# A change to a kernel

A Trainium2 kernel in raw Bass. Each change is traced through the code before it is run; then its result is given, and at the end why.

## The inputs

From the reference program:

~~~python
D_MODEL = 1024
BATCH = 1
SEQ = 512
DEPTH = 1
HEAD_DIM = 64
N_HEADS_NSA = 8
N_KV_NSA = 2
GROUP_NSA = N_HEADS_NSA // N_KV_NSA
N_HEADS_FOX = 8
MIX_WIDTH = (N_HEADS_NSA + N_HEADS_FOX) * HEAD_DIM
NSA_Q_W = N_HEADS_NSA * HEAD_DIM
NSA_KV_W = N_KV_NSA * HEAD_DIM
FOX_W = N_HEADS_FOX * HEAD_DIM
PROJ_SIZES = (NSA_Q_W, NSA_KV_W, NSA_KV_W, NSA_KV_W, NSA_KV_W, NSA_KV_W, NSA_KV_W,
              3 * N_HEADS_NSA, FOX_W, FOX_W, FOX_W, N_HEADS_FOX)
IN_WIDTH = sum(PROJ_SIZES)
D_FF = 2816
D_PLE = 256
ROPE_THETA = 500000.0
ROT_DIM = HEAD_DIM // 4
CMP_BLOCK = 32
CMP_STRIDE = 16
CMP_HIDDEN = 256
SEL_BLOCK = 64
SEL_TOPK = 16
WINDOW = 512
NSA_Q_BLOCK = 32
FOX_Q_BLOCK = 128
FORCED_SCORE = 1e6
EPS = 1e-6
NEG = -1e30
N_META = 16
HGRN_HEADS = 8
HGRN_EXPAND = 128
HGRN_FDIM = HGRN_HEADS * HGRN_EXPAND
HGRN_VDIM = D_MODEL
HGRN_HEAD_V = HGRN_VDIM // HGRN_HEADS
CONV_DIM = D_MODEL
CONV_WIDTH = 3
FFN_CONV_WIDTH = 3
CHUNK = 64
IN_TOTAL = sum(IN_SIZES)
def setup_inputs(seed=0):
    out = dict(first_inputs(seed))
    for name, value in second_inputs(seed + 1).items():
        if name != "x":
            out[name + "_2"] = value
    return out
def setup_inputs(seed=0):
    import zlib
    import numpy as np
    out = dict(_drawn_inputs(seed))
    spreads = {}
    factors = {'q_norm_nsa': 2.757,
     'k_norm_cmp': 3.819,
     'k_norm_slc': 5.796,
     'k_norm_win': 6.628,
     'cmp_pos_k': 8.0,
     'cmp_pos_v': 3.469,
     'ffn2_norm': 3.491,
     'ple_gate_norm': 6.872,
     'ple_norm': 2.844,
     'lb_param_2': 8.0,
     'attn_norm_w_2': 4.246,
     'hgrn_norm_w_2': 61.747,
     'ffn_norm_w_2': 26.692,
     'ffn_conv_b_2': 40.075,
     'final_norm_w_2': 7.79}
    for name, (base, spread) in spreads.items():
        noise = np.random.default_rng([zlib.crc32(name.encode()), seed]).standard_normal(out[name].shape)
        drawn = base * np.exp(spread * noise) if base else spread * noise
        out[name] = jnp.asarray(drawn.astype(out[name].dtype))
    for name, factor in factors.items():
        out[name] = (out[name] * factor).astype(out[name].dtype)
    return out
~~~

## The kernel

This version passes the check below. Parts that the changes do not touch are left out, as marked.

~~~python
from contextlib import ExitStack
import concourse.bass as bass
from concourse import mybir
F32 = mybir.dt.float32
F32R = mybir.dt.float32r
BF16 = mybir.dt.bfloat16
U8 = mybir.dt.uint8
ACT = mybir.ActivationFunctionType
ALU = mybir.AluOpType
AX_X = mybir.AxisListType.X
P = 128
D = 1024
KD = D // P
S = 512
M = 16
T = M + S
TT = S // P
F = 2816
FT = F // P
HD = 64
NH = 8
NKV = 2
# ... lines 23 to 36 left out
U_QA, U_KC, U_VC, U_KS, U_VS, U_KW, U_VW, U_QF, U_KF, U_VF = 0, 4, 5, 6, 7, 8, 9, 10, 14, 18
U_N = 22
# ... lines 39 to 56 left out
ROWS = [
    [("ffn1_norm", 8), ("mix_norm", 8), ("ffn2_norm", 8), ("ple_gate_norm", 8), ("ple_norm", 8),
     ("out_norm_nsa", 4), ("out_norm_fox", 4), ("attn_norm_w_2", 8), ("ffn_norm_w_2", 8),
     ("ffn_conv_b_2", 22), ("hgrn_norm_w_2", 1)],
    [("conv_w_2", 24), ("ffn_conv_w_2", 66), ("lb_param_2", 16)],
    [("cmp_pos_k", 16), ("cmp_pos_v", 16), ("final_norm_w_2", 8)],
]
HEAD_ROWS = ["q_norm_nsa", "k_norm_slc", "k_norm_win", "q_norm_fox", "k_norm_fox", "k_norm_cmp"]
NROWS = [sum(n for _, n in r) for r in ROWS]
NROWS[2] += len(HEAD_ROWS)
def column(name, c=0):
    for t, rows in enumerate(ROWS):
        at = 0
        for n, k in rows:
            if n == name:
                return t, at + c
            at += k
        if t == 2:
            return t, at + HEAD_ROWS.index(name)
    raise KeyError(name)
def raw_count(u):
    return 16 * (u // 2 + 1) + (32 if u >= GATE_UNIT and u % 2 == GATE_UNIT % 2 else 0)
def used_count(u):
    return 1 + 2 * (u + 1) + 6 * sum(u >= w for w in (W_DN1 + 10, W_DN2 + 10, W_PLP, W_DN3 + 10))
CMP, FOX = 2, 3
BRANCHES = (0, 1, FOX)
BLOCKS = (0, 3, 1, 2)
STEPS = [step for n in range(NH) for step in [(n, 0, CMP)] + [(n, i, b) for i in BLOCKS for b in BRANCHES]]
# ... lines 85 to 92 stand in the diff
    return 5 + n % 2
def slot(s):
    n, i, b = STEPS[s]
    return len(BRANCHES) * i + BRANCHES.index(b)
def tile0(first):
    return used_count(first - 1) if first else 1
SMALL = 5
SLOTS = [(lv, g) for lv in range(-1, LEVELS) for g in range(2)]
SLOT_AT = {3 + 7 * k // 5: step for k, step in enumerate(SLOTS)}
SCORES_AT = 31
HALVES = 32
META_LEVELS = range(-1, 4)
def slot_count(lv, g):
    return 2 * (lv + 1) + g + 1
def copy_count(lv, g):
    return 2 * (lv - SMALL) + g + 1
def meta_updates(lv):
    return 1 if lv < 0 else 3 if 2 << lv < M else 1
def level_updates():
    n, ready, decayed, meta = 0, {}, {}, {}
    for lv, g in SLOTS:
        n += 2 if 0 <= lv < LEVELS - 1 else 1
        ready[lv, g] = n
        if 0 <= lv < LEVELS - 1:
            n += 1
            decayed[lv, g] = n
        if g == 0 and lv - 2 in META_LEVELS:
            n += meta_updates(lv - 2)
# ... lines 121 to 131 left out
def build(nc, a, out):
    ctx = ExitStack()
    with ctx:
# ... lines 135 to 141 left out
        def at(name, shape, off, dt=F32):
            return nc.alloc_sbuf_tensor_at(name, shape, dt, offset=base + off)
# ... lines 144 to 149 left out
        XN = area(2 * KD * T * 4)
        xh = at("xh", [P, KD, T], XN, F32R)
        xl = at("xl", [P, KD, T], XN + KD * T * 4, F32R)
# ... lines 153 to 170 left out
        cols = sb("cols", [P, 3, P])
        ones1 = sb("ones1", [P, 1])
        epsc = sb("epsc", [P, 1])
        warm = sb("warm", [P, 4])
        negones = sb("negones", [FL0 + NH, P])
        headsel = sb("headsel", [FL0 + NH, NH])
        forget_b = sb("forget_b", [FL0 + NH, 1])
        rbs = sb("rbs", [P, T])
        std = sb("std", [P, 112])
        rstd = sb("rstd", [P, 112])
        lb = sb("lb", [P, 2, 8])
        lbt = sb("lbt", [P, 4, 8])
        ttm = sb("ttm", [P, 2, VH, 8])
        decay8 = sb("decay8", [P, VH])
        Vm = sb("Vm", [P, 2, P])
        AR = area(2 * FT * S * 4)
        act_h = at("act_h", [P, FT, S], AR, F32R)
        act_l = at("act_l", [P, FT, S], AR + FT * S * 4, F32R)
        x_tok = at("x_tok", [P, TT, D], AR)
        meta_tok = at("meta_tok", [M, D], AR + 16384)
        rows_t = at("rows_t", [P, 3, P], AR + 20480)
        levels_f = at("levels_f", [P, 6, 32], AR + 22528)
        causal_f = at("causal_f", [P, P], AR + 26624)
        cmpneg_f = at("cmpneg_f", [P, TT, 32], AR + 27136)
        uT = at("uT", [P, U_N, S], AR)
        R2 = AR + U_N * S * 4
        w1 = at("w1", [P, 2, 16, CH], R2)
        blk = at("blk", [P, 2, 16, NKV, 32], R2 + 32768)
# ... lines 199 to 205 stand in the diff
        kcsq = at("kcsq", [P, 64], R2 + 42240)
        kcr = at("kcr", [P, 64], R2 + 42496)
        vcmp = at("vcmp", [P, NKV, TT, HD], AR + U_KS * S * 4)
        cstat = sb("cstat", [P, 4, 2 * TT])
        gsig = at("gsig", [P, TT, 24], R2 + 43264)
        w2 = at("w2", [P, 2, 2, HD], R2 + 43776)
        stat = at("stat", [P, 4, 12], R2 + 44800)
        otok = at("otok", [P, TT, D], XN + 4096)
        qs = at("qs", [P, 2, S], AR + U_KC * S * 4, F32R)
        FOX_SLOT = (W_OUT1 + 1) % 2
        kfox = whi[:, FOX_SLOT, :].rearrange("p (e x s) -> p e x s", e=2, x=2)
        qfox = wlo[:, FOX_SLOT, 0:2 * S].rearrange("p (e s) -> p e s", e=2)
# ... lines 218 to 224 stand in the diff
        mixl = at("mixl", [P, KD, T], AR + KD * T * 4, F32R)
        plxh = at("plxh", [P, KD, T], AR + 45056, F32R)
        plxl = at("plxl", [P, KD, T], AR + 45056 + KD * T * 4, F32R)
        out2h = at("out2h", [P, KD, T], AR + 16896, F32R)
        out2l = at("out2l", [P, KD, T], AR, F32R)
        rbsq = at("rbsq", [P, T], TMP + 3 * T * 4)
        gateT = at("gateT", [P, KD, S], AR)
        eT = at("eT", [P, KD, T], XN + KD * T * 4)
        p_tok = at("p_tok", [P, TT, DP], COS)
        p_h = at("p_h", [P, 2, S], COS, F32R)
        p_l = at("p_l", [P, 2, S], XN, F32R)
        LEFT = AR + 71168
        Q = at("Q", [P, VH, T], AR)
        YB = at("YB", [P, KD, T], AR)
        Fg = at("Fg", [P, VH, T], AR + 16896)
        V = at("V", [P, TT + 1, D], AR + 50688)
        GA = at("GA", [P, KD, T], AR + 33792)
        K = at("K", [P, VH, T], AR + 50688)
        A32 = at("A32", [P, VH, TT, 32], AR + 50688 + 16896)
        Ad = at("Ad", [P, VH, S], AR + 73728)
        Am = sb("Am", [M, VH, M])
        Amx = at("Amx", [P, 2, S], COS)
        vmeta = [at("vmeta0", [M, UC], HEADONES), at("vmeta1", [M, UC], LEFT)]
        x_meta = at("x_meta", [P, KD, 48], LEFT + 1024, F32R)
        Tev = at("Tev", [P, 4224], AR + 16896)
        Tod = at("Tod", [P, 4 * T], TMP)
        hs = at("hs", [P, VH, T], XN)
        hsqs = at("hsqs", [P, VH, T], XN + KD * T * 4)
        hgain = at("hgain", [P, KD, S], XN)
        y_tok = at("y_tok", [P, TT, D], AR + 4096)
        assert place["end"] <= SLAB, place["end"]
        ps = ctx.enter_context(nc.psum_tensor("ps", [P, 8, 512], F32))
# ... lines 257 to 326 left out
        v_ready = sem("v_ready")
# ... lines 328 to 339 left out
        score_done = sem("score_done")
# ... lines 341 to 344 left out
        vcmp_ready = sem("vcmp_ready")
        exp_done = sem("exp_done")
        trans_done = sem("trans_done")
        ptev_done = sem("ptev_done")
        pv_done = sem("pv_done")
        o_step = sem("o_step")
        o_done = sem("o_done")
# ... lines 352 to 440 left out
        def _(sp):
# ... lines 442 to 459 left out
            for name in HEAD_ROWS:
                for half in range(2):
                    sp.dma_start(rows_t[r:r + 1, 2, half * HD:(half + 1) * HD], a[name]).then_inc(rows_in, 16)
# ... lines 463 to 465 left out
            def constants_in():
# ... lines 467 to 472 left out
                const(forget_b[FL0:FL0 + NH, :], a["b_forget"].rearrange("a n -> n a"))
# ... lines 474 to 518 left out
            for c0, c1, col0 in ((0, FL0, GA_C), (FL0, FL0 + NH, FL_C), (FL0 + NH, P, 0)):
# ... lines 520 to 554 left out
        def _(pool):
# ... lines 556 to 587 left out
            def k_lo_of(n, half, src, hi_part, lo_part, ready=k_hi, done=k_lo):
                for e in range(2):
                    pool.wait_ge(ready, n + 2)
                    nc.gpsimd.tensor_tensor(lo_part[e * HD:(e + 1) * HD], src, hi_part[half * HD:(half + 1) * HD].bitcast(F32),
                                            ALU.subtract).then_inc(done, 1)
                    pool.wait_ge(done, n + e + 1)
            def q_lo_of(n, q, u, ready, done):
                e = n % 2
                d, other = slice(e * HD, (e + 1) * HD), slice((1 - e) * HD, (2 - e) * HD)
                pool.wait_ge(ready, n + 1)
                nc.gpsimd.tensor_tensor(q[other, e, :], uT[d, u + n // 2, :], q[d, e, :].bitcast(F32), ALU.subtract).then_inc(done, 1)
                pool.wait_ge(done, n + 1)
            def fox_lo_of(n):
                e = n % 2
                q_lo_of(n, qfox, U_QF, fox_q_hi, fox_q_lo)
                if n:
                    pool.wait_ge(fox_k_lo, 2)
                    k_lo_of(2 * n, e, uT[e * HD:(e + 1) * HD, U_KF + n // 2, :], kfox[:, e, 0, :], kfox[:, e, 1, :], fox_k_hi, fox_k_lo)
            def keys_lo(g):
                for n, (b, t, of) in enumerate(NSA_KEYS):
                    if of == g:
                        k_lo_of(2 * n, g, uT[g * HD:(g + 1) * HD, t, :], ksel[:, g, b, 0, :], ksel[:, g, b, 1, :])
            pool.wait_ge(lo_ready, W_OUT1 - 2)
            keys_lo(0)
            lo(W_OUT1 - 2, W_OUT1 % 2)
            pool.wait_ge(lo_ready, W_OUT1 - 1)
            keys_lo(1)
            lo(W_OUT1 - 1, 1 - W_OUT1 % 2)
            pool.wait_ge(lo_ready, W_OUT1)
            for n in range(2):
                q_lo_of(n, qs, U_QA, q_hi, q_lo)
            lo(W_OUT1, W_OUT1 % 2)
            pool.wait_ge(lo_ready, W_OUT1 + 1)
# ... lines 621 to 627 stand in the diff
            nc.gpsimd.memset(A32[:], 0.0).then_inc(a32_zero, 1)
            nc.gpsimd.memset(Ad[:, 0:HG, :], 0.0).then_inc(az, 1)
            lo(W_IN2 + 3, (W_IN2 + 3) % 2)
            nc.gpsimd.memset(Ad[:, HG:VH, :], 0.0).then_inc(az, 1)
            lo_run(W_IN2 + 4, W_END)
        @block.scalar
        def _(act):
            def hi(u, slot, landed, used=None, n=UNIT):
                act.wait_ge(raw_in[slot], landed)
                if used is not None:
                    act.wait_ge(tiles_done, used)
                nc.scalar.activation(whi[:, slot, 0:n], raw[:, slot, 0:n], ACT.Copy).then_inc(hi_ready, 1)
            def hi_at(first, off, i):
                u = first + off
                hi(u + 2 * i, u % 2, raw_count(u) + 16 * i, tile0(first) + 2 * (off - 1) + 4 * i)
            def hi_one(u, n=UNIT):
                if u < W_END:
                    hi(u, u % 2, raw_count(u), used_count(u - 2) if u >= 2 else None, n)
            def square_of(m, n, src, c0, total=3):
                if n > total:
                    act.wait_ge(sq_added, (KD - 1) * m + n - total)
                nc.scalar.activation(tmp[:, n % total if n else total, c0:T], src, ACT.Square).then_inc(sq_ready, 1)
            def root(m, first, at_=0):
                act.wait_ge(ssq_done, m + 1)
                nc.scalar.activation(std[:, at_ + first:at_ + 5], ps[:, SSQ, at_ + first:at_ + 5], ACT.Sqrt, bias=epsc[:, 0:1],
                                     scale=1.0 / D).then_inc(std_ready, 1)
            def rounded(w, n, dst, gain, c0):
                act.wait_ge(h_ready, KD * w + n + 1)
# ... lines 656 to 751 left out
            def head_std(n):
# ... lines 753 to 755 left out
                nc.scalar.activation(tmp[:, 1, 0:S], ps[:, SUM_BANK, :], ACT.Sqrt, bias=epsc[:, 0:1], scale=1.0 / HD).then_inc(ustd, 1)
            def windows(t, kind):
                for par in range(2):
                    for g in range(NKV):
                        s0 = uT[g * HD:(g + 1) * HD, t, par:par + 1]
                        win = bass.AP(tensor=s0.tensor, offset=s0.offset, ap=[s0.ap[0], [2, CB // 2], [CS, NC]])
                        nc.scalar.activation(blk[par * HD:(par + 1) * HD, kind, :, g, 0:NC], win, ACT.Copy).then_inc(blk_cp, 1)
            def keys_hi(g):
                for b, t, of in NSA_KEYS:
                    for e in range(2):
                        if of == g:
                            nc.scalar.activation(ksel[e * HD:(e + 1) * HD, g, b, 0, :], uT[g * HD:(g + 1) * HD, t, :], ACT.Copy).then_inc(k_hi, 1)
            def values(n):
                act.wait_ge(vtr, n + 1)
                nc.scalar.activation(vtok[:, :, n * P:(n + 1) * P], ps[:, turn_bank(n), :].rearrange("p (i d) -> p i d", i=TT),
                                     ACT.Copy).then_inc(v_ready, 1)
            def fox_values(b):
                act.wait_ge(tiles_done, tile0(W_IN1) + 12 + 8 + b + 1)
                for i in range(2 * (b % 2), 2 * (b % 2) + 2):
                    nc.scalar.activation(vtok[:, i, 2 * P + b // 2 * UC:2 * P + (b // 2 + 1) * UC], ps[:, b, i % 2 * UC:(i % 2 + 1) * UC],
                                         ACT.Copy, scale=rstd[:, 1 + i:2 + i]).then_inc(vf_ready, 1)
            def stage_q(n):
                d = slice(n % 2 * HD, (n % 2 + 1) * HD)
                nc.scalar.activation(qs[d, n % 2, :], uT[d, U_QA + n // 2, :], ACT.Copy).then_inc(q_hi, 1)
            def stage_fox_q(n):
                d = slice(n % 2 * HD, (n % 2 + 1) * HD)
# ... lines 782 to 825 left out
            for n in range(2):
                for mt in range(2):
                    c0 = HID0 + HD * (2 * n + mt)
# ... lines 829 to 841 left out
            nc.scalar.activation(kcr[:], ps[:, SMALL_BANK, HID0 + 192:HID0 + 256], ACT.Sqrt, bias=epsc[:, 0:1], scale=1.0 / HD).then_inc(cmp_sq, 1)
            head_std(12)
            head_square_of(13)
            values(0)
            hi_one(W_OUT1)
            head_std(13)
            fox_values(0)
            fox_values(1)
            for n in range(2):
                stage_q(n)
            act.wait_ge(vcmp_zero, 1)
            for i in range(TT):
                r = slice(32 * i, 32 * i + 32)
                nc.scalar.activation(vcmp[r, :, i, :], ps[r, SMALL_BANK, HID0 + 64:HID0 + 192].rearrange("p (g d) -> p g d", g=NKV),
                                     ACT.Copy).then_inc(vcmp_ready, 1)
            nc.scalar.activation(warm[:, 0:1], epsc[:], ACT.Exp).then_inc(warmed, 1)
            values(1)
            fox_values(2)
            act.wait_ge(tiles_done, used_count(W_OUT1 - 1))
            stage_fox_q(0)
            fox_values(3)
            def head_square(n, h0, h1, done):
                i, c0 = BLOCKS[n // 2], n % 2 * S
                k = n + (8 if h0 else 0)
                act.wait_ge(o_done, done)
                if k:
                    act.wait_ge(osq_done, k)
# ... lines 869 to 877 stand in the diff
                if s < NS:
                    n, i, b = STEPS[s]
                    w = (i + 1) * P
                    act.wait_ge(nmax_done, s + 1)
                    if s >= 3:
                        act.wait_ge(trans_done, s - 2)
                        if STEPS[s - 3][2] == CMP:
                            act.wait_ge(csum_done, STEPS[s - 3][0] + 1)
                    if b == CMP:
                        nc.scalar.activation(prob[:, s % 3, 0:P], prob[:, s % 3, 0:P], ACT.Exp).then_inc(exp_done, 1)
                    else:
                        nc.scalar.activation(prob[:, s % 3, 0:w], ps[:, s % 3, 0:w], ACT.Exp, bias=stat[:, 0, slot(s):slot(s) + 1],
                                             accum_out=stat[:, 1, slot(s):slot(s) + 1]).then_inc(exp_done, 1)
                    if s == FOX:
                        stage_fox_q(1)
                    if 1 <= n < NH - 1:
                        if (i, b) == (BLOCKS[1], 0):
                            stage_q(n + 1)
                        if (i, b) == (BLOCKS[1], 1):
                            stage_fox_q(n + 1)
                if s - SQ0 in range(0, 6 * TT, 3):
                    head_square((s - SQ0) // 3, 0, EARLY, PER_HEAD * EARLY)
                if s in LAST_AT:
                    for half in range(2):
                        last_square(2 * LAST_AT.index(s) + half)
                if s >= LAG_T:
# ... lines 904 to 912 stand in the diff
            for n in range(2 * TT - 4, 2 * TT):
                last_square(n)
            act.wait_ge(osq_added, 1)
            nc.scalar.activation(std[:, 0:8], std[:, 8:16], ACT.Sqrt, bias=epsc[:, 0:1], scale=1.0 / S).then_inc(ostd, 1)
            for n in range(KD):
                act.wait_ge(otr, n + 1)
                gain = col("out_norm_nsa", n) if n < 4 else col("out_norm_fox", n - 4)
                nc.scalar.activation(mixh[:, n, M:T], ps[:, 4 + n % 4, :], ACT.Copy, scale=gain).then_inc(xh_ready, 1)
                if n == 3:
                    hi_one(W_OUT1 + 1)
            act.wait_ge(xl_ready, 3 * KD)
            square(W_OUT1, lambda n: pass_on(2, 2, n, xh, "ffn2_norm", M))
            hi_one(W_UP2 + 2)
            root(2, 1)
            hi_one(W_UP2 + 3)
            act.wait_ge(pT_done, 2)
            for e in range(2):
                nc.scalar.activation(p_h[:, e, :], ps[:, 4 + e, :], ACT.Copy).then_inc(ph_ready, 1)
            ffn_up(1, W_UP2, ahead=1, last=False)
            for n in range(KD):
                act.wait_ge(tiles_done, tile0(W_PLP) + n + 1)
                nc.scalar.activation(eT[:, n, M:T], ps[:, E_BANK[n], :], ACT.Copy).then_inc(e_ready, 1)
            hi_one(W_DN2 + 1)
            act.wait_ge(e_ready, KD)
            act.wait_ge(actl_done, 2 * FT)
            for n in range(KD):
                square_of(3, n, eT[:, n, M:T], M)
# ... lines 940 to 1022 left out
            for p in range(1, HALVES + 1):
                if p % 2 == 0:
                    i, j = divmod(p // 2 - 1, 4)
# ... lines 1026 to 1111 left out
        def _(dve):
# ... lines 1113 to 1116 left out
            def add_square(m, n, c0, total=3):
# ... lines 1118 to 1120 left out
                nc.vector.tensor_tensor(tmp[:, total, c0:T], tmp[:, total, c0:T], tmp[:, n % total, c0:T], ALU.add).then_inc(sq_added, 1)
# ... lines 1122 to 1133 left out
            def ffn_up(g, first, conv=False):
                with dve.Fori(0, F // UC) as i:
# ... lines 1136 to 1143 left out
                    if conv:
                        for j in range(2):
# ... lines 1146 to 1151 left out
                            nc.vector.tensor_scalar(y, at_[:, M:T], wc(2), bc, ALU.mult, ALU.add).then_inc(conv_step, 1)
                            dve.wait_ge(conv_step, s0 + 1)
                            nc.vector.scalar_tensor_tensor(y, at_[:, M - 1:T - 1], wc(1), y, ALU.mult, ALU.add).then_inc(conv_step, 1)
                            dve.wait_ge(conv_step, s0 + 2)
                            nc.vector.scalar_tensor_tensor(y, at_[:, M - 2:T - 2], wc(0), y, ALU.mult, ALU.add).then_inc(conv_step, 1)
# ... lines 1157 to 1168 left out
            def ffn_down(first, scale, rest=None):
                for n in range(KD):
                    dve.wait_ge(tiles_done, used_count(first + 9) + n + 1)
                    nc.vector.scalar_tensor_tensor(h[:, n, M:T], ps[:, n, :], scale, h[:, n, M:T],
                                                   ALU.mult, ALU.add).then_inc(h_ready, 1)
# ... lines 1174 to 1194 left out
            for n in ("q_norm_nsa", "q_norm_fox"):
                nc.vector.tensor_scalar(col(n), col(n), HD ** -0.5, None, ALU.mult).then_inc(q_scaled, 1)
# ... lines 1197 to 1203 left out
            nc.vector.tensor_tensor(lbt[:, 2, :], lbt[:, 0, :], lbt[:, 1, :], ALU.add).then_inc(lb_step, 1)
# ... lines 1205 to 1209 left out
            nc.vector.tensor_scalar(lb[:, 1, :], lb[:, 0, :], -1.0, 1.0, ALU.mult, ALU.add).then_inc(p2_free, P2)
# ... lines 1211 to 1215 left out
            def stage_fox_k(n, halves=(0, 1)):
                e = n % 2
                for f in halves:
                    nc.vector.tensor_copy(kfox[f * HD:(f + 1) * HD, e, 0, :],
                                          uT[e * HD:(e + 1) * HD, U_KF + n // 2, :]).then_inc(fox_k_hi, 1)
            def stage_fox_c(n):
                nc.vector.tensor_scalar(negsel[0:FL0 + NH, n % 4, :], negones[:], headsel[:, n:n + 1], None, ALU.mult).then_inc(c_staged, 1)
# ... lines 1223 to 1236 left out
            def rope(n):
                t = ROPED[n]
                if t in NORMED:
                    dve.wait_ge(unorm, NORMED.index(t) + 1)
# ... lines 1241 to 1246 left out
                nc.vector.tensor_tensor(uT[:, t, :], tmp[:, 2, 0:S], tmp[:, 3, 0:S], ALU.add).then_inc(rope_step, 1)
            def positions(n, kind):
# ... lines 1249 to 1251 left out
                for g in range(NKV):
                    nc.vector.tensor_tensor(blk[:, kind, :, g, 0:NC], blk[:, kind, :, g, 0:NC], pos, ALU.add).then_inc(blk_ready, 1)
# ... lines 1254 to 1274 left out
            nc.vector.tensor_tensor(gateT1[:], ps[0:FL0 + NH, 2, :], rbs[0:FL0 + NH, M:T], ALU.mult).then_inc(u_ready, 1)
# ... lines 1276 to 1282 left out
            nc.vector.tensor_scalar(flg[2][:], gateT1[FL0:FL0 + NH, :], forget_b[FL0:FL0 + NH, 0:1], None, ALU.add).then_inc(fl_v, 1)
# ... lines 1284 to 1300 left out
            nc.vector.tensor_tensor_scan(cum[:], ones1[0:8, 0:1].to_broadcast([8, S]), flg[1][:], 0.0,
                                         ALU.mult, ALU.add).then_inc(fl_v, 1)
# ... lines 1303 to 1313 left out
            dve.wait_ge(fl_v, 5)
            nc.vector.tensor_copy(csplit[0:NH, :], cum[:]).then_inc(fl_v, 1)
            dve.wait_ge(fl_v, 6)
            nc.vector.tensor_tensor(csplit[FL0:FL0 + NH, :], cum[:], csplit[0:NH, :].bitcast(F32), ALU.subtract).then_inc(fl_v, 1)
            head_norm(12)
            dve.wait_ge(cmp_sq, 2)
            nc.vector.reciprocal(kcr[:], kcr[:]).then_inc(cmp_step, 1)
            dve.wait_ge(cmp_step, 1)
            nc.vector.scalar_tensor_tensor(kcmp[:], ps[:, SMALL_BANK, HID0:HID0 + 64], col("k_norm_cmp"), kcr[:], ALU.mult, ALU.mult).then_inc(cmp_step, 1)
            head_norm(13)
            dve.wait_ge(vtr, 2)
            nc.vector.tensor_scalar(negsel[:].rearrange("p n q -> p (n q)"), rbs[:, M:T], 0.0, None, ALU.mult).then_inc(fl_v, 1)
            dve.wait_ge(k_lo, 8)
            nc.vector.memset(vcmp[:], 0.0).then_inc(vcmp_zero, 1)
            dve.wait_ge(fl_v, 8)
            for n in range(4):
                stage_fox_c(n)
            dve.wait_ge(gc_ready, TT)
            o_n = [0]
            def weigh(st, c0, c1, g0, gates):
                nc.vector.reciprocal(st[:, 2, c0:c1], st[:, 1, c0:c1]).then_inc(o_step, 1)
                dve.wait_ge(o_step, o_n[0] + 1)
                nc.vector.tensor_tensor(st[:, 3, g0:g0 + gates.shape[-1]], st[:, 2, g0:g0 + gates.shape[-1]], gates, ALU.mult).then_inc(o_step, 1)
                o_n[0] += 2
                dve.wait_ge(o_step, o_n[0])
            dve.wait_ge(tiles_done, used_count(W_OUT1 - 1))
            stage_fox_k(0)
            dve.wait_ge(fox_k_hi, 2)
# ... lines 1342 to 1348 stand in the diff
                    dve.wait_ge(score_done, s + 1)
                    if b == CMP:
                        blocks = lambda x: x.rearrange("p (i k) -> p i k", i=TT)
                        cmax = cstat[:, 0, TT * (n % 2):TT * (n % 2 + 1)]
                        nc.vector.tensor_reduce(cmax, blocks(ps[:, s % 3, 0:P]), AX_X, ALU.max, negate=True).then_inc(cmax_done, 1)
                        dve.wait_ge(cmax_done, n + 1)
                        if s >= 3:
                            dve.wait_ge(trans_done, s - 2)
                        nc.vector.tensor_tensor(blocks(prob[:, s % 3, 0:P]), blocks(ps[:, s % 3, 0:P]),
                                                cmax.unsqueeze(2).to_broadcast([P, TT, 32]), ALU.add).then_inc(nmax_done, 1)
                    else:
                        nc.vector.tensor_reduce(stat[:, 0, slot(s):slot(s) + 1], ps[:, s % 3, 0:w], AX_X, ALU.max,
                                                negate=True).then_inc(nmax_done, 1)
                    if s == FOX:
                        stage_fox_k(1)
                    if 1 <= n < NH - 1:
                        if (i, b) == (BLOCKS[0], FOX) and n + 3 < NH:
                            stage_fox_c(n + 3)
                if 2 <= s < NS + 2 and STEPS[s - 2][2] == CMP:
                    n = STEPS[s - 2][0]
# ... lines 1369 to 1383 stand in the diff
                    if b == 0:
                        dve.wait_ge(exp_done, q + 3)
                        weigh(stat, c, c + 3, c, gsig[:, i, 3 * n:3 * n + 2])
                    dve.wait_ge(pv_done, q + 1)
# ... lines 1388 to 1400 stand in the diff
            nc.vector.reciprocal(rstd[:, 0:8], std[:, 0:8]).then_inc(orstd, 1)
            dve.wait_ge(orstd, 1)
            for half in range(2):
                for i in range(TT):
                    nc.vector.tensor_scalar(diag[:, half, i, :], ident[:], rstd[:, 2 * i + half:2 * i + half + 1], None,
                                            ALU.mult).then_inc(diag_made, 1)
            for n in range(KD):
                gain = col("out_norm_nsa", n) if n < 4 else col("out_norm_fox", n - 4)
                dve.wait_ge(xh_ready, 2 * KD + n + 1)
                nc.vector.scalar_tensor_tensor(mixl[:, n, M:T], ps[:, 4 + n % 4, :], gain, mixh[:, n, M:T].bitcast(F32),
                                               ALU.mult, ALU.subtract).then_inc(xl_ready, 1)
            for n in range(KD):
                dve.wait_ge(tiles_done, tile0(W_OUT1) + n + 1)
                nc.vector.tensor_tensor(h[:, n, M:T], h[:, n, M:T], ps[:, n % 4, :], ALU.add).then_inc(h_ready, 1)
                rest_of(3, n, xh, xl, "ffn2_norm", M)
                if n:
                    add_square(2, n, M)
            rsqrt(2, 1)
            keep_spread(2, True)
            ffn_up(1, W_UP2)
            dve.wait_ge(ph_ready, 2)
            dve.wait_ge(tiles_done, tile0(W_UP2) + 2 * 22)
            for e in range(2):
                nc.vector.tensor_tensor(p_l[:, e, :], ps[:, 4 + e, :], p_h[:, e, :].bitcast(F32), ALU.subtract).then_inc(pl_ready, 1)
            for n in range(1, KD):
                add_square(3, n, M)
            ffn_down(W_DN2, 0.5, lambda n: rest_of(4, n, plxh, plxl, "ple_gate_norm", M))
# ... lines 1428 to 1439 left out
            def gate_added(n):
# ... lines 1441 to 1445 left out
                nc.vector.tensor_tensor(h[:, n, M:T], h[:, n, M:T], t, ALU.add).then_inc(h_ready, 1)
# ... lines 1447 to 1468 left out
            with dve.Fori(0, 4) as i:
# ... lines 1470 to 1480 left out
                for j in range(2):
                    dve.wait_ge(sig_done, 4 * i + j + 3)
                    nc.vector.tensor_scalar(Fg[:, bass.ds(2 * i + j, 1), :], tmp[:, 2 + j:3 + j, :], lb[:, 1, bass.ds(2 * i + j, 1)],
                                            lb[:, 0, bass.ds(2 * i + j, 1)], ALU.mult, ALU.add).then_inc(p2_free, 1)
# ... lines 1485 to 1550 left out
            for p in range(1, HALVES + 1):
                if p % 2 == 0:
                    i, j = divmod(p // 2 - 1, 4)
# ... lines 1554 to 1569 left out
            for n in range(2, 4):
                with dve.Fori(0, 4) as i:
# ... lines 1572 to 1579 left out
                    if n == 2:
                        for j in range(2):
                            scaled(t2[j], j, rb4)
                        for j in range(2):
# ... lines 1584 to 1593 left out
                            nc.vector.scalar_tensor_tensor(y1, tmp[:, j:j + 1, C0:T - 1], wc(1), y1, ALU.mult, ALU.add).then_inc(p2_step, 1)
                            dve.wait_ge(p2_step, s0 + 2)
                            y2 = YB[:, bass.ds(2 * i + j, 1), C0 + 2:T]
                            nc.vector.scalar_tensor_tensor(y2, tmp[:, j:j + 1, C0:T - 2], wc(0), y2, ALU.mult, ALU.add).then_inc(p2_free, 2)
# ... lines 1598 to 1613 left out
            for u in range(4):
# ... lines 1615 to 1620 left out
                nc.vector.tensor_tensor(V[0:M, 0, f], ps[0:M, 3 * (u % 2), 0:UC], vmeta[u % 2][:], ALU.add).then_inc(vev, 1)
# ... lines 1622 to 1630 left out
            def head_gated(n):
# ... lines 1632 to 1635 left out
                nc.vector.tensor_tensor(GA[:, n, :], GA[:, n, :], YB[:, n, :], ALU.add).then_inc(normed, 1)
# ... lines 1637 to 1657 left out
            for n in range(KD):
                dve.wait_ge(tiles_done, tile0(W_OUT2) + n + 1)
                nc.vector.tensor_tensor(halves(h[:, n, C0:T]), halves(h[:, n, C0:T]), bank2(n % 4, C0), ALU.add).then_inc(h_ready, 1)
# ... lines 1661 to 1673 left out
        def _(pe):
# ... lines 1675 to 1883 left out
            def turned(n):
                t = ROPED[n]
                if t in NORMED:
                    pe.wait_ge(unorm, NORMED.index(t) + 1)
# ... lines 1888 to 1892 left out
            def hidden(n):
# ... lines 1894 to 1896 left out
                for mt in range(2):
                    c0 = HID0 + HD * (2 * n + mt)
# ... lines 1899 to 1907 left out
            def compressed():
                pe.wait_ge(hid_ready, 4)
                pe.wait_ge(cmp_out_in, 32)
                for e in range(2):
                    for kt in range(2):
                        last = mm(ps[e * HD:(e + 1) * HD, SMALL_BANK, HID0:HID0 + 64], w2[:, 0, kt, :],
# ... lines 1914 to 1951 left out
            fox_tile(0)
            hidden(0)
            turned(4)
            fox_tile(1)
            square_sum(6)
            turned(5)
            gates_turned()
            fox_tile(2)
            square_sum(7)
            turned(6)
            fox_tile(3)
            square_sum(8)
            hidden(1)
            fox_tile(4)
            square_sum(9)
            fox_tile(5)
            fox_tile(6)
            square_sum(10)
            compressed()
            fox_tile(7)
            square_sum(11)
            compressed_sum()
            fox_values(0)
            square_sum(12)
            values(0)
            fox_values(1)
            square_sum(13)
# ... lines 1979 to 1985 stand in the diff
                    w = (i + 1) * P
                    out_ = ps[:, s % 3, 0:w]
                    if s == 0:
                        pe.wait_ge(vf_ready, 6)
                        pe.wait_ge(k_lo, 8)
                        pe.wait_ge(cmp_step, 2)
                        pe.wait_ge(unorm, 4)
                        pe.wait_ge(rope_step, 3 * len(ROPED))
                    if i == 0 and b == 0:
                        pe.wait_ge(q_lo, n + 1)
                    if s == FOX:
                        pe.wait_ge(fl_v, 7)
                    if i == 0 and b == FOX:
                        pe.wait_ge(fox_q_lo, n + 1)
                        pe.wait_ge(fox_k_lo, 2 * (n + 1))
                        pe.wait_ge(c_staged, n + 1)
                    if s >= 3:
                        pe.wait_ge(exp_done, s - 2)
                    q_ = qfox if b == FOX else qs
                    if b == CMP:
                        mm(out_, ident_b[:], cmpneg[:].rearrange("p i k -> p (i k)"), start=True, stop=False, skip_group_check=True)
                        d = slice(e * HD, (e + 1) * HD)
                        for t in range(TT):
                            for c in range(0, P, 32):
                                last = mm(ps[c:c + 32, s % 3, 32 * t:32 * t + 32], uT[d, U_QA + n // 2, t * P + c:t * P + c + 32],
                                          kcmp[d, 32 * it:32 * it + 32], start=False, stop=True, skip_group_check=True)
                    else:
                        mm(ps[:, s % 3, w - P:w], ident_b[:], causal[:], start=True, stop=False, skip_group_check=True)
                        keys = [kfox[:, e, x, 0:w] if b == FOX else ksel[:, it, b, x, 0:w] for x in range(2)]
                        if b == FOX:
                            mm(out_, negsel[:, n % 4, :], csplit[:, 0:w], start=False, stop=False, skip_group_check=True)
                        for x in range(2):
                            last = mm(out_, q_[:, e, i * P:(i + 1) * P], keys[x], start=False, stop=(x == 1), skip_group_check=True)
                    last.then_inc(score_done, 1)
                if LAG_T <= s < NS + LAG_T:
                    q = s - LAG_T
# ... lines 2022 to 2053 stand in the diff
                for i in range(TT):
                    pe.wait_ge(diag_made, n // 4 * TT + i + 1)
                    last = mm(ps[:, 4 + n % 4, i * P:(i + 1) * P], otok[:, i, n * P:(n + 1) * P], diag[:, n // 4, i, :],
                              start=True, stop=True)
                last.then_inc(otr, 1)
            def out_products(n, k):
                return products(n % 4, n % 2, (W_OUT1 + n // 2) % 2, (mixh, mixl), WHOLE, 1, k)
            for n in range(4):
                turned_out(n)
            pe.wait_ge(lo_ready, W_OUT1 + 1)
            for k in range(KD):
                pe.wait_ge(xl_ready, 2 * KD + k + 1)
                for n in range(2):
                    last = out_products(n, k)
                    if k == KD - 1:
                        last.then_inc(tiles_done, 1)
                if k < 4:
                    turned_out(4 + k)
            for n in range(2, KD):
                if n % 2 == 0:
                    pe.wait_ge(lo_ready, W_OUT1 + n // 2 + 1)
                if n >= 4:
                    pe.wait_ge(h_ready, 2 * KD + n - 3)
                for k in range(KD):
                    last = out_products(n, k)
                last.then_inc(tiles_done, 1)
            opening(W_UP2, W_UP2 % 2, 3, after_square(2), lambda: norm_sums(2, True), lambda: norm_spread(2, True))
            pe.wait_ge(p_in, 16)
# ... lines 2082 to 2186 left out
            for p in range(1, HALVES + 1):
                t, half = divmod(p - 1, 2)
                i, j = divmod(t, 4)
# ... lines 2190 to 2317 left out
def constants():
# ... lines 2319 to 2323 left out
    out["k_headones"] = (r[:, None] // HD == r[None, :] // HD).astype(f)
    rot_dim = HD // 4
# ... lines 2326 to 2330 left out
    for b in range(0, P, HD):
# ... lines 2332 to 2342 left out
    out["k_headsel"] = np.concatenate([np.eye(NH, dtype=f), np.zeros((FL0 - NH, NH), f), np.eye(NH, dtype=f)])
# ... lines 2344 to 2365 left out
~~~

## The check

Each version is built for the chip and then run in the instruction-level simulator with its race detector on. The run must end, and the outputs must be finite and agree with the reference within bounds. A version can fail by a data race, a semaphore race, a deadlock, NaN or inf, wrong values, a read of memory that it has not written, or a refusal by the build. The simulator fills memory that was never written with NaN and refuses most reads of bytes that still belong to an earlier tile.

## Change 1, to the kernel above

~~~diff
--- before.py
+++ after.py
@@ -85,8 +85,23 @@
 PER_HEAD = 1 + len(BRANCHES) * TT
 NS = len(STEPS)
 NSA_KEYS = [(b, t, g) for g in range(NKV) for b, t in enumerate((U_KS, U_KW))]
-LAG_T, LAG_V, LAG_O = 2, 4, 5
+LAG_T = 2
+GROUPS = NH * TT
+SLOTS_T = 6
 GATE_OF = (2, 0, 1)
+def group(s):
+    n, r = divmod(s, PER_HEAD)
+    return TT * n + max(r - 1, 0) // len(BRANCHES)
+FIRST = [s for s in range(NS) if s == 0 or group(s) != group(s - 1)] + [NS, NS + 2]
+VALUES_AT = {FIRST[g + 2]: g for g in range(GROUPS)}
+def values_at(q):
+    return FIRST[group(q) + 2]
+def out_at(s):
+    return [q for q in range(NS) if values_at(q) + max(1, 4 + q - FIRST[group(q) + 1] if group(q) < GROUPS - 1 else 4 + q - NS) == s]
+LAST_OUT = values_at(NS - 1) + len(BRANCHES)
+def out_column(s):
+    n, i, b = STEPS[s]
+    return len(BRANCHES) * HD if b == CMP else HD * BRANCHES.index(b)
 def taken(t):
     return t + 1 if t < U_QF else t + 2
 def turn_bank(n):
@@ -199,7 +214,7 @@
         vtok = at("vtok", [P, TT, 768], R2)
         ksel = at("ksel", [P, NKV, 2, 2, S], R2 + 12288, F32R)
         prob = at("prob", [P, 3, S], R2 + 28672)
-        probT = at("probT", [P, 3, TT, P], R2 + 34816)
+        probT = at("probT", [P, SLOTS_T, TT, P], XN + 20480)
         diag = at("diag", [P, 2, TT, P], R2 + 28672)
         hid = at("hid", [P, 2, 2, NKV, 32], R2 + 40960)
         kcmp = at("kcmp", [P, 64], R2 + 41984)
@@ -218,7 +233,7 @@
         negsel = at("negsel", [P, 4, P], AR + U_VW * S * 4, F32R)
         csplit = at("csplit", [P, S], AR + U_VS * S * 4, F32R)
         cum = at("cum", [NH, S], R2 + 38912)
-        osq = at("osq", [P, S], XN + 28672)
+        osq = at("osq", [P, S], XN)
         flg = [at("flg_ln", [NH, S], R2 + 30720), at("flg_log", [NH, S], R2 + 36864), at("flg_in", [NH, S], R2 + 28672)]
         gateT1 = at("gateT1", [FL0 + NH, S], R2 + 40960)
         mixh = at("mixh", [P, KD, T], AR, F32R)
@@ -621,7 +636,7 @@
             for n in range(2):
                 fox_lo_of(n)
             for n in range(2, NH):
-                pool.wait_ge(o_done, PER_HEAD * (n - 1) + 2)
+                pool.wait_ge(score_done, PER_HEAD * (n - 1) + 5)
                 q_lo_of(n, qs, U_QA, q_hi, q_lo)
                 fox_lo_of(n)
             lo_run(W_OUT1 + 1, W_IN2 + 3)
@@ -869,9 +884,9 @@
                 nc.scalar.activation(osq[:, 0:(h1 - h0) * HD], otok[:, i, c0 + h0 * HD:c0 + h1 * HD], ACT.Square,
                                      accum_out=rstd[:, k - n + 2 * i + n % 2:k - n + 2 * i + n % 2 + 1]).then_inc(osq_done, 1)
             EARLY = NH - 3
-            SQ0 = PER_HEAD * EARLY + LAG_O + 1
+            SQ0 = PER_HEAD * EARLY + 11
             LAST0 = PER_HEAD * (NH - 1)
-            LAST_AT = [LAST0 + LAG_O + 1 + TT, LAST0 + LAG_O + 3 + TT]
+            LAST_AT = [NS - 1, NS + 1]
             def last_square(n):
                 head_square(n, EARLY, NH, LAST0 + 1 + (n // 2 + 1) * len(BRANCHES))
             for s in range(NS + LAG_T):
@@ -904,9 +919,9 @@
                     q = s - LAG_T
                     n, i, b = STEPS[q]
                     act.wait_ge(trans_done, q + 1)
-                    if q >= 3:
-                        act.wait_ge(pv_done, q - 2)
-                    nc.scalar.activation(probT[:, q % 3, 0:i + 1, :],
+                    if q >= SLOTS_T:
+                        act.wait_ge(pv_done, q - SLOTS_T + 1)
+                    nc.scalar.activation(probT[:, q % SLOTS_T, 0:i + 1, :],
                                          ps[:, 3 + q % 3, 0:(i + 1) * P].rearrange("p (k q) -> p k q", k=i + 1),
                                          ACT.Copy).then_inc(ptev_done, 1)
             nc.scalar.activation(warm[:, 1:2], epsc[:], ACT.Sqrt).then_inc(warmed, 1)
@@ -1342,7 +1357,7 @@
             for f in range(2):
                 nc.vector.tensor_tensor(kfox[f * HD:(f + 1) * HD, 0, 1, :], uT[0:HD, U_KF, :], kfox[0:HD, 0, 0, :].bitcast(F32),
                                         ALU.subtract).then_inc(fox_k_lo, 1)
-            for s in range(NS + LAG_O):
+            for s in range(LAST_OUT + 1):
                 if s < NS:
                     n, i, b = STEPS[s]
                     w = (i + 1) * P
@@ -1369,15 +1384,17 @@
                     dve.wait_ge(exp_done, s - 1)
                     nc.vector.tensor_reduce(cstat[:, 1, TT * (n % 2):TT * (n % 2 + 1)], blocks(prob[:, (s - 2) % 3, 0:P]), AX_X,
                                             ALU.add).then_inc(csum_done, 1)
-                if s >= LAG_O:
-                    q = s - LAG_O
+                if 1 <= s // PER_HEAD < NH - 1 and s % PER_HEAD == 9:
+                    stage_fox_k(s // PER_HEAD + 1)
+                for q in out_at(s):
                     n, i, b = STEPS[q]
+                    ob, oc = 6 + group(q) % 2, out_column(q)
                     if b == CMP:
                         c = TT * (n % 2)
                         dve.wait_ge(csum_done, n + 1)
                         weigh(cstat, c, c + TT, c, gsig[:, :, 3 * n + GATE_OF[0]])
                         dve.wait_ge(pv_done, q + 1)
-                        nc.vector.tensor_tensor(otok[:, :, HD * n:HD * (n + 1)], ps[:, 6 + q % 2, 0:TT * HD].rearrange("p (i d) -> p i d", i=TT),
+                        nc.vector.tensor_tensor(otok[:, :, HD * n:HD * (n + 1)], ps[:, ob, oc:oc + TT * HD].rearrange("p (i d) -> p i d", i=TT),
                                                 cstat[:, 3, c:c + TT].unsqueeze(2).to_broadcast([P, TT, HD]), ALU.mult).then_inc(o_done, 1)
                         continue
                     c = slot(q)
@@ -1388,13 +1405,10 @@
                     c0 = (S if b == FOX else 0) + HD * n
                     o = otok[:, i, c0:c0 + HD]
                     if b == FOX:
-                        nc.vector.tensor_scalar(o, ps[:, 6 + q % 2, 0:HD], stat[:, 2, c:c + 1], None,
-                                                ALU.mult).then_inc(o_done, 1)
+                        nc.vector.tensor_scalar(o, ps[:, ob, oc:oc + HD], stat[:, 2, c:c + 1], None, ALU.mult).then_inc(o_done, 1)
                     else:
                         dve.wait_ge(o_done, q)
-                        nc.vector.scalar_tensor_tensor(o, ps[:, 6 + q % 2, 0:HD], stat[:, 3, c:c + 1], o, ALU.mult, ALU.add).then_inc(o_done, 1)
-                    if 1 <= s // PER_HEAD < NH - 1 and (i, b) == (BLOCKS[1], 0):
-                        stage_fox_k(s // PER_HEAD + 1)
+                        nc.vector.scalar_tensor_tensor(o, ps[:, ob, oc:oc + HD], stat[:, 3, c:c + 1], o, ALU.mult, ALU.add).then_inc(o_done, 1)
             dve.wait_ge(osq_done, 16)
             nc.vector.tensor_tensor(std[:, 8:16], rstd[:, 0:8], rstd[:, 8:16], ALU.add).then_inc(osq_added, 1)
             dve.wait_ge(ostd, 1)
@@ -1979,7 +1993,7 @@
             values(1)
             fox_values(2)
             fox_values(3)
-            for s in range(NS + LAG_V):
+            for s in range(FIRST[-1] + 1):
                 if s < NS:
                     n, i, b = STEPS[s]
                     e, it = n % 2, n // 4
@@ -2022,32 +2036,33 @@
                     n, i, b = STEPS[q]
                     if s == LAG_T:
                         pe.wait_ge(vf_ready, 8)
-                    if s == LAG_V:
-                        pe.wait_ge(v_ready, 2)
                     pe.wait_ge(exp_done, q + 1)
                     if q >= 3:
                         pe.wait_ge(ptev_done, q - 2)
                     for k in range(i + 1):
                         last = nc.tensor.transpose(ps[:, 3 + q % 3, k * P:(k + 1) * P], prob[:, q % 3, k * P:(k + 1) * P], ident[:])
                     last.then_inc(trans_done, 1)
-                if s >= LAG_V:
-                    q = s - LAG_V
-                    n, i, b = STEPS[q]
-                    pe.wait_ge(ptev_done, q + 1)
-                    if q >= 2:
-                        pe.wait_ge(o_done, q - 1)
-                    if b == CMP:
-                        if n == 0:
-                            pe.wait_ge(vcmp_ready, TT)
-                        last = mm(ps[:, 6 + q % 2, 0:TT * HD], probT[:, q % 3, 0, :], vcmp[:, n // 4].rearrange("p i d -> p (i d)"),
-                                  start=True, stop=True)
-                    else:
-                        v0 = 2 * P + HD * n if b == FOX else b * P + HD * (n // 4)
-                        for k in range(i + 1):
-                            for c in range(0, P, 32):
-                                last = mm(ps[c:c + 32, 6 + q % 2, 0:HD], probT[:, q % 3, k, c:c + 32], vtok[:, k, v0:v0 + HD],
-                                          start=(k == 0), stop=(k == i))
-                    last.then_inc(pv_done, 1)
+                if s in VALUES_AT:
+                    g = VALUES_AT[s]
+                    if g == 0:
+                        pe.wait_ge(v_ready, 2)
+                        pe.wait_ge(vcmp_ready, TT)
+                    if g >= 2:
+                        pe.wait_ge(o_done, FIRST[g - 1])
+                    for q in range(FIRST[g], min(FIRST[g + 1], NS)):
+                        n, i, b = STEPS[q]
+                        ob, oc = 6 + g % 2, out_column(q)
+                        pe.wait_ge(ptev_done, q + 1)
+                        if b == CMP:
+                            last = mm(ps[:, ob, oc:oc + TT * HD], probT[:, q % SLOTS_T, 0, :], vcmp[:, n // 4].rearrange("p i d -> p (i d)"),
+                                      start=True, stop=True)
+                        else:
+                            v0 = 2 * P + HD * n if b == FOX else b * P + HD * (n // 4)
+                            for k in range(i + 1):
+                                for c in range(0, P, 32):
+                                    last = mm(ps[c:c + 32, ob, oc:oc + HD], probT[:, q % SLOTS_T, k, c:c + 32], vtok[:, k, v0:v0 + HD],
+                                              start=(k == 0), stop=(k == i))
+                        last.then_inc(pv_done, 1)
             def turned_out(n):
                 if n >= 4:
                     pe.wait_ge(xl_ready, 2 * KD + n - 3)
~~~

### Trace

1. Hunks in order.
 - Constants: `LAG_V` and `LAG_O` go; `SLOTS_T = 6`, `group`, `FIRST`, `VALUES_AT`, `out_at`, `LAST_OUT` and `out_column` arrive.
 - `probT` grows to 6 slots at XN+20480; `osq` moves to XN.
 - Pool: the wait for heads 2..7 changes from `o_done` to `score_done`.
 - ScalarE: `SQ0`, `LAST_AT`, the `probT` slot index and its `pv_done` wait.
 - VectorE: the loop runs to `LAST_OUT + 1`; `stage_fox_k` moves; outputs run per `out_at(s)` from bank `6 + group(q) % 2`, column `out_column(q)`.
 - TensorE: the loop runs to `FIRST[-1] + 1`; value products are issued per group into one bank.

2. Tables. PER_HEAD = 13 and NS = 104. Within a head, r = 0..3 gives group 0, then 4..6, 7..9 and 10..12. FIRST = 0, 4, 7, 10, 13, 17, ..., 91, 95, 98, 101, 104, 106. `VALUES_AT` maps 7→0, 10→1, ..., 101→29, 104→30, 106→31. TensorE's loop ends at s = 106, so every group is issued.

3. Output schedule. For a four-step group, `max(1, 4 + q - FIRST[g+1])` gives 1, 1, 2, 3; for a three-step group it gives 1, 2, 3. Group 0 outputs at 8, 8, 9, 10; group 1 at 11, 12, 13. Group 30 outputs at 105, 106, 107 and group 31 at 107, 108, 109. At 107 the list yields q = 100 before 101. `LAST_OUT` = 106 + 3 = 109, so nothing is dropped, and `o_done` still counts in q order.

4. Memory. `probT` takes 6·4·128·4 = 12288 bytes, XN+20480..32768, inside the 33792-byte XN area. `otok` ends at XN+20480, and `osq` occupies XN..2048, below `otok` at XN+4096. Older users of these bytes are `xh`/`xl`, read by earlier TensorE work. ScalarE writes `probT` after `trans_done`, and `osq` after `o_done`, both of which follow that work. `p_l` at XN and the new `xh` come later, behind `osq_added`. Omitted declarations cannot be inspected.

5. Is a `probT` slot overwritten before use? q = 6 waits `pv_done` ≥ 1, which is q = 0's product; in general q waits for q−6. TensorE reads q = FIRST[g].. after `ptev_done` ≥ q+1. The reuse is covered.

6. Could the six slots deadlock? Group g needs `ptev` of FIRST[g+1]−1, which needs `pv` of FIRST[g+1]−7, before FIRST[g] since a group has at most four steps. The transpose at s = FIRST[g+2] needs `exp` of s−2, which sits behind `ptev` of s−5 on ScalarE, so behind `pv` of s−11; two groups span at most seven steps, so that belongs to an earlier group. `pe.wait_ge(o_done, FIRST[g - 1])` wants group g−2, output at VectorE steps FIRST[g]+1..+3, and those scores are already issued. No cycle appears.

7. PSUM columns. Branches use 0, 64 and 128; CMP uses 192..448, within 512. Each step's `start=True` clears bits in a bank where earlier steps have already stopped, and it leaves their data alone. Partial sums therefore survive.

8. Score-side checks. Pool waits `score_done` ≥ 13(n−1)+5 before rewriting `qs[other, e]`. Its former readers are head n−2's scores, long finished. `stage_fox_k` at r = 9 is the old position (r = 4 plus lag 5), and head n−1's FOX scores are complete by then. The `fox_k_lo` wait remains in TensorE's code.

9. Statistics. `stat` slot c is rewritten at q+13, while its output runs by at most q+8, earlier on VectorE; `exp` of q+13 waits for `nmax_done`, after those reads. `cstat` alternates by head parity, and CMP output is at 13n+8. Both fit.

10. Head squares. SQ0 = 76, and steps 76, 79, ..., 97 wait `o_done` ≥ 65; q = 64 outputs at FIRST[21]+3 = 72. `LAST_AT` = 103, 105 wait 95 and 98; those outputs are at VectorE steps 101 and 104. VectorE does not need ScalarE's step 105 to reach them. The rest follow the loop.

11. New sharing: all steps of a group write one bank. Can VectorE read q's columns while TensorE writes q+1 there? Its direct wait is only `dve.wait_ge(pv_done, q + 1)`. Take group 1: TensorE issues q = 4, 5, 6 into bank 7 at s = 10. VectorE outputs q = 4 at s = 11, and that iteration first executes `dve.wait_ge(score_done, s + 1)`, that is 12. Score 11 is issued after all of group 1's products. The Trainium skill's TensorE page says matmuls start and complete in program order, so the bank is quiet. The score wait closes this case.

12. Does that closure hold to the end? Group 29: products at 101, output at 102, under `score_done` ≥ 103; it holds. Group 30: products at 104, output of q = 98 at 105. The score wait sits under `if s < NS:`, and 105 is not below 104. VectorE then has for q = 98 (b = 0): `exp_done` ≥ 101, `weigh`, `pv_done` ≥ 99 and `o_done` ≥ 98. None names q = 99 or 100.

13. TensorE at s = 104: after q = 98's last product increments `pv_done` to 99, the loop goes to q = 99 with only `pe.wait_ge(ptev_done, 100)`. Block i = 2 gives 3·4 = 12 matmuls into bank 6, columns 64..128, over all four quadrants. Meanwhile VectorE's `scalar_tensor_tensor` reads bank 6, columns 0..64, all 128 partitions. `o_done` ≥ FIRST[29] = 95 concerns older groups. Nothing orders these two accesses.

14. Could timing always separate them? `ptev` of 99 is ScalarE work from step 101, before `exp` of 102, which TensorE's transpose at s = 104 already awaited. Thus q = 99's wait is already met and its matmuls follow at once, just as `pv_done` = 99 releases VectorE. Group 31 repeats it in bank 7: q = 101 is read at 107 after `pv_done` ≥ 102 while q = 102 and 103 are still due.

15. Is disjoint-column access enough? The skill's PSUM page says a TensorE write and a VectorE access to the same bank and quadrant at once raise a collision even at disjoint columns. The removed code alternated banks by `q % 2` and held TensorE with `o_done` ≥ q−1, so the bank being read was not written.

16. Weighing. Layout, slot counts, schedules and the steady-state bank sharing all close. The last two groups lose the score wait that kept TensorE out of the bank being read. The likely first failure is an unordered PSUM bank conflict at VectorE step 105 on bank 6, then on bank 7. Byte ranges are disjoint, so values would be correct if the check looked only at bytes; that is the main remaining doubt.

Verdict before the run: it fails with a data race (chance of passing: 35 in 100).

### Result

The version failed with a data race.

~~~text
PsumBankConflict: PSUM bank conflict (core 0): DVE READ(ps) and the earlier PE WRITE(ps) both use PSUM bank 6, partitions 0-31, and nothing orders them: the earlier instruction is PE instruction #4041 and engine DVE is only synchronized with PE instructions through #4028.
Prior Instruction I-8795 :  PE Matmult out=[dt.float32@ps_set+3200:[[4096, 32], [1, 64]]] in=[dt.float32@vtok_92_set+1472:[[3072, 128], [1, 64]], dt.float32@probT_95_set+2176:[[3072, 128], [1, 32]]] start_tensor_calc=False stop_tensor_calc=True tile_size=(128, 32) tile_position=(0, 0) 
Current Instruction I-3978 : DVE TensorScalarPtr wait:S[o_done]>=98 out=[dt.float32@otok_106_set+1472:[[4096, 128], [1, 64]]] in=[dt.float32@ps_set+3072:[[4096, 128], [1, 64]], dt.float32@stat_105_set+39:[[48, 128], [1, 1]], dt.float32@otok_106_set+1472:[[4096, 128], [1, 64]]] op0=AluOpType.mult reverse0=False op1=AluOpType.add reverse1=False apply_transpose=False is_tensor_scalar_addr=False is_scalar_tensor_tensor=True is_tensor_tensor_scan=False negate_second_output=False  update:S[o_done]++1
~~~

## Trying a fix

Steps 12 to 14 found this. DVE reads column 0 of bank 6 (`ps` 3072) for q = 98 at `o_done` >= 98. PE #4041 writes column 128 (3200) for q = 100. `pv_done` >= 99 reaches only #4028; the output needs its whole group's products.

~~~diff
--- before.py
+++ after.py
@@ -1402,5 +1402,5 @@
                         dve.wait_ge(exp_done, q + 3)
                         weigh(stat, c, c + 3, c, gsig[:, i, 3 * n:3 * n + 2])
-                    dve.wait_ge(pv_done, q + 1)
+                    dve.wait_ge(pv_done, FIRST[group(q) + 1])
                     c0 = (S if b == FOX else 0) + HD * n
                     o = otok[:, i, c0:c0 + HD]
~~~

Group 30 now waits for `pv_done` 101 and group 31 for 104, so no product of the read bank is open; CMP groups keep the score wait. The last products need only `o_done` 95 and 98, and ScalarE's step 105 needs 98, all from groups before 30, so no cycle forms. `FIRST[32]` is 104, the exact final count. The remaining risk is a later fault in left-out code, such as reuse of the moved `probT` or `osq` bytes. Chance of passing: 89 in 100.

The patched version passed the check.

The run confirms the wait: the last two groups' outputs, groups 30 and 31, are now ordered behind their products, though the patched version was not run on a chip. The patch cures the fault and keeps the grouping. Before group 30 the score wait, or for q = 97 the wait for its own product, the group's last, already ordered the outputs behind their group's products, so the only overlap that the patch removes is the one in groups 30 and 31 that was the fault. The output of q = 98 does not use the products of q = 99 and 100; it only has to be ordered against them. The CMP branch still has `dve.wait_ge(pv_done, q + 1)`. Its last output is at step 99, under the score wait, so it could take the group wait too but does not need it.

## Why change 1 failed

Two engines must not use one PSUM bank and quadrant at once, disjoint columns included; the rule is from the Trainium skill's PSUM page. A chip can raise the collision and return wrong reads.

Before the change, banks alternated by `q % 2`, and TensorE's `o_done` wait held back reuse of the bank being read. With a bank per group, a read has to be ordered against every product of its group. Since TensorE issues them without waiting for the outputs of that group, the read has to wait for the last one.

The trace in hindsight. Steps 12 and 13 decided it: the score wait ends at NS, and a wait on a step's own product does not cover the rest of its group.

Step 13 is false in "Block i = 2 gives 3·4 = 12 matmuls": q = 99 is head 7, r = 8, so i = `BLOCKS[2]` = 1 and there are 2·4 = 8. The finding is unaffected, and 8 + 4 + 1 = 13 matches the distance from #4028 to #4041.

The result settles the doubt in step 16: the check goes by bank, not bytes. The second place named, group 31 in bank 7, was not reached by the failing run; the patched version closes it with `pv_done` ≥ 104. Step 12's "None names q = 99 or 100" holds only for their value products: `exp_done` ≥ 101 does wait for the exps of q = 99 and 100, which does not order their products. Step 4 rested partly on omitted declarations.

To carry over. When several products are grouped into one PSUM bank, check that each read is ordered against every product in the same bank and quadrant, either by waiting for the last of them or by holding the later ones until the read is done, and recheck the loop's tail, where a guard such as `if s < NS:` removes waits that had ordered it by accident.
